# A change to a kernel

A Trainium2 kernel in Tile. Each change is traced through the code before it is run; then its result is given, and at the end why.

## The inputs

From the reference program:

~~~python
D_MODEL = 2048
BATCH = 1
SEQ = 256
DEPTH = 2
GRID_W = 64
CTX_LEN = 256
N_MIXERS = 4
NORM_EPS = 1e-6
POOL_WINDOWS = (2, 4, 8, 16)
POOL_GROUP = D_MODEL // len(POOL_WINDOWS)
NA_HEAD_DIM = 64
NA_HEADS = D_MODEL // NA_HEAD_DIM
NA_KH = 8
NA_KW = 16
ROPE_BASE = 10000.0
SG_CHUNK = 128
SG_WIDTH = D_MODEL
SG_GROUPS = 16
RW_HEAD_DIM = 64
RW_HEADS = D_MODEL // RW_HEAD_DIM
RW_DECAY_LORA = max(32, int(round(1.8 * D_MODEL ** 0.5 / 32)) * 32)
RW_ICLR_LORA = max(32, int(round(1.8 * D_MODEL ** 0.5 / 32)) * 32)
RW_GATE_LORA = max(32, int(round(0.6 * D_MODEL ** 0.8 / 32)) * 32)
RW_GN_EPS = 64e-5
D_FF = 5504
kernel_name = "hybrid_pool_natten_gmlp_rwkv7_dit"
~~~

The reference program's inputs, by name, type and shape:

~~~text
x: float32 [1, 256, 2048]
c: float32 [1, 2048]
ctx: float32 [1, 256, 2048]
c_ctx: float32 [2048]
norm1_g: float32 [2, 2048]
norm2_g: float32 [2, 2048]
w_mod: float32 [2, 2048, 12288]
b_mod: float32 [2, 12288]
ffn_w_gate: float32 [2, 2048, 5504]
ffn_w_up: float32 [2, 2048, 5504]
ffn_conv_w: float32 [2, 3, 5504]
ffn_conv_b: float32 [2, 5504]
ffn_w_down: float32 [2, 5504, 2048]
final_norm_g: float32 [2048]
pool_w: float32 [1, 4, 512, 512]
pool_b: float32 [1, 2048]
pool_scale: float32 [1, 2048]
na_w_qkv: float32 [1, 2048, 6144]
na_rpb: float32 [1, 32, 15, 31]
na_w_o: float32 [1, 2048, 2048]
sg_w_in: float32 [0, 2048, 4096]
sg_b_in: float32 [0, 4096]
sg_norm_g: float32 [0, 2048]
sg_w_s: float32 [0, 16, 128, 128]
sg_b_s: float32 [0, 16, 128]
sg_w_o: float32 [0, 2048, 2048]
rw_mu: float32 [0, 2, 6, 2048]
rw_w_rkv: float32 [0, 3, 2048, 2048]
rw_w0: float32 [0, 2, 2048]
rw_w1: float32 [0, 2, 2048, 96]
rw_w2: float32 [0, 2, 96, 2048]
rw_a0: float32 [0, 2, 2048]
rw_a1: float32 [0, 2, 2048, 96]
rw_a2: float32 [0, 2, 96, 2048]
rw_g1: float32 [0, 2048, 256]
rw_g2: float32 [0, 256, 2048]
rw_k_k: float32 [0, 2048]
rw_k_a: float32 [0, 2048]
rw_r_k: float32 [0, 32, 64]
rw_ln_g: float32 [0, 2048]
rw_ln_b: float32 [0, 2048]
rw_w_o: float32 [0, 2048, 2048]
~~~

## The kernel

This version passes the check below. Parts that the changes do not touch are left out, as marked.

~~~python
from contextlib import ExitStack
import numpy as np
import concourse.bass as bass
import concourse.tile as tile
from concourse import mybir
from concourse.masks import make_identity
from concourse._compat import with_exitstack
F32 = mybir.dt.float32
F32R = mybir.dt.float32r
AF = mybir.ActivationFunctionType
ALU = mybir.AluOpType
AX = mybir.AxisListType
PSUM = bass.MemoryType.PSUM
P = 128
D = 2048
KT = D // P
T = 256
F = 5504
NF = F // P
H = 32
W = 64
EPS = 1e-6
MASKED = -1.0e30
PAD = 8
POOL_WINDOWS = (2, 4, 8, 16)
NS = 8
NC = 6
LEAD = 18
RATE = 20
PMAX = 30
PACE = 3.5
NRH = 3
GATES = (16, 22)
_VEC = [
# ... lines 35 to 40 left out
_OFF = {}
# ... lines 42 to 45 left out
NVEC = _n
@with_exitstack
def kernel_body(ctx: ExitStack, tc: tile.TileContext, xT, cxT, wmod, wg, wu, wd, wp,
                         wq, wv, wo, vec, cc, rope, inv, strips, out):
    nc = tc.nc
    main = ctx.enter_context(tc.tile_pool(name="main", bufs=1))
    wst = ctx.enter_context(tc.tile_pool(name="wst", bufs=3))
    whp = ctx.enter_context(tc.tile_pool(name="whp", bufs=3))
    ap0 = ctx.enter_context(tc.tile_pool(name="ap0", bufs=1))
    pp = ctx.enter_context(tc.tile_pool(name="pp", bufs=1, space=PSUM))
    nbank = [None]
    def bank(tag, name):
        if tag == "d" and nbank[0] is not None:
            nbank[0] += 1
            if nbank[0] % 4 == 0:
                tag = "m"
        return pp.tile([P, 512], F32, tag=tag, bufs={"gu": 4, "d": 3, "m": 1}[tag], name=name)
    def flat(a):
        return a.rearrange("p s t -> p (s t)")
    vt = main.tile([P, NVEC], F32, name="vt")
    nc.sync.dma_start(vt, vec)
    def V(name):
        a, b = _OFF[name]
        return vt[:, a:b]
    ones = main.tile([P, P], F32, name="ones")
    nc.gpsimd.memset(ones, 1.0)
    minus_half = main.tile([P, 4], F32, name="minus_half")
    nc.gpsimd.memset(minus_half, -0.5)
    ident = main.tile([P, P], F32, name="ident")
    make_identity(nc, ident)
    sc2 = main.tile([P, KT, 2], F32, name="sc2")
    nc.sync.dma_start(sc2, cc)
    nc.scalar.activation(sc2, sc2, AF.Silu)
    hl = main.tile([P, KT, T], F32, name="hl")
# ... lines 80 to 82 left out
    RING = {"wst": 3, "wm": 2, "wa": 1}
    rooms = ["wst"] * 3 + ["wm"] * 2 + ["wa"]
    def lend(ks):
        rooms[:] = [r for r in rooms if r in RING or r in ks] + [k for k in ks if k not in rooms]
    def stage(name):
        r = rooms.pop(0)
        rooms.append(r)
        if r in RING:
            return wst.tile([P, 1024], F32, tag=r, bufs=RING[r], name=name)
        return ap0.tile([P, 1024], F32, tag=f"A{r}", name=name)
    LAST = [None]
    def load(src, cols, name):
        ts = []
        for j in range(0, cols, 1024):
            n = min(1024, cols - j)
            t = stage(f"{name}_{j}")
            LAST[0] = nc.sync.dma_start(t[:, :n], src(j, j + n)).ins
            ts.append((t, n))
        return ts
    def split(ts, name, share=0):
        parts = []
        for j, (t, n) in enumerate(ts):
            turn[0] += 1
            pools = [whp] * 3 + extra
            pool = pools[turn[0] % len(pools)]
            hi = pool.tile([P, 1024], F32R, tag="wh", name=f"{name}h{j}")
            lo = pool.tile([P, 1024], F32R, tag="wl", name=f"{name}l{j}")
            with ExitStack() as behind:
                for ins in hold:
                    behind.enter_context(tc.issue_after(ins))
                nc.scalar.copy(hi[:, :n], t[:, :n])
                eng = nc.gpsimd if share and turn[0] % share == 0 else nc.vector
                eng.tensor_tensor(lo[:, :n], t[:, :n], hi[:, :n].bitcast(F32), op=ALU.subtract)
            parts.append((hi, lo))
        return parts
    def ld(src, name, share=0):
        return split(load(lambda a, b: src[:, a:b], 2048, name), name, share)
    modT = {}
    both = (0, 1)
    def by_row(ps, at):
        return ps.rearrange("p (i j c) -> p i c j", i=4, j=4)[:, :, at : at + 2, :]
    def finish_mod(l, ch, mt):
        which, q = divmod(ch, 4)
        mt2 = flat(mt)
        nc.vector.tensor_tensor(mt2, mt2, V(f"bm_{l}")[:, 8 * ch : 8 * ch + 8], op=ALU.add)
        if which in (1, 4):
            nc.vector.scalar_tensor_tensor(mt2, mt2, 1.0, V(f"g{1 if which == 1 else 2}_{l}")[:, 8 * q : 8 * q + 8],
                                           op0=ALU.add, op1=ALU.mult)
        modT[l, ch] = mt
    def mod_pe(chs, sc, pool):
        ps = bank("m", f"mod{chs[0]}")
        for c, ch in enumerate(chs):
            for g in range(4):
                ts = load(lambda a, b: wmod[0, ch, g, :, a:b], 2048, f"wm0_{ch}_{g}")
                for j in range(4):
                    at = 32 * (4 * g + j) + 30 - 2 * c
                    nc.tensor.matmul(ps[32 * j : 32 * j + 32, :], sc[:, at : at + 32],
                                     ts[j // 2][0][:, 512 * (j % 2) : 512 * (j % 2) + 512],
                                     start=(c == 0 and g == 0), stop=(ch == chs[-1] and g == 3),
                                     tile_position=(0, 32 * j))
                if ch == chs[-1] and g == 3:
                    ev = pool.tile([P, 512], F32, tag="t2", name=f"modev{ch}")
# ... lines 145 to 147 left out
        with tc.high_priority() if ch in (0, 4, 8, 16) else ExitStack():
# ... lines 149 to 151 left out
            for c, ch in enumerate(chs):
                r = main.tile([P, 4, 2], F32, name=f"modT0_{ch}")
                nc.vector.tensor_reduce(out=r, in_=by_row(p2, 2 * c), axis=AX.X, op=ALU.add)
                finish_mod(0, ch, r)
    m0 = main.tile([P, 4, 4, 2], F32, name="modT0")
    for q in range(4):
        modT[0, 20 + q] = m0[:, q]
    m1 = main.tile([P, 24, 4, 2], F32, name="modT1")
    for ch in range(24):
        modT[1, ch] = m1[:, ch]
    def mod_pieces(pool):
        sums = pool.tile([P, 32, 16], F32, name="modr")
# ... lines 164 to 166 left out
        def fold(acc, at, name):
            t = f0.tile([P, 512], F32, tag="t2", name=f"modu_{name}")
            nc.vector.transpose(t, acc)
            ins = nc.vector.tensor_reduce(out=sums[:, at], in_=t.rearrange("p (k r) -> p k r", r=32), axis=AX.X,
                                          op=ALU.add)
            folded[:] = [ins.ins]
        tags = ["wm"] * 2
        def staged(name):
            tags.append(tags.pop(0))
            if tags[-1] == "macc":
                return pool.tile([P, 1024], F32, tag="macc", bufs=1, name=name)
            return wst.tile([P, 1024], F32, tag="wm", bufs=RING["wm"], name=name)
        def sums_of(name):
            return wst.tile([P, 1024], F32, tag="wa", bufs=1, name=name).rearrange("p (s n) -> p s n", s=2)
# ... lines 181 to 211 left out
        def second_gates():
# ... lines 213 to 228 left out
            for k in range(0, KT, 2):
# ... lines 230 to 235 left out
                yield 1.5
            tags.append("macc")
        def spread(lo, n, c, name):
            with tc.high_priority():
# ... lines 240 to 260 left out
    def M(l, which, k, s):
        return modT[l, which * 4 + k // 4][:, k % 4, s : s + 1]
    class Norm:
        def __init__(self, streams, pool, name, ends=1):
            self.streams, self.pool, self.name, self.ends = streams, pool, name, ends
            self.n = T * len(streams)
            self.acc = None
            self.last = []
        def add(self, h_of, k):
            sq = self.pool.tile([P, 512], F32, tag="t2", name=f"{self.name}q{k}")
            with self.urgent(k):
                for s in self.streams:
                    nc.scalar.activation(sq[:, T * s : T * s + T], h_of(s)[:, k, :], AF.Square)
                if k >= KT - self.ends:
                    self.last.append(sq)
                elif self.acc is None:
                    self.acc = sq
                else:
                    nc.vector.tensor_tensor(self.acc[:, : self.n], self.acc[:, : self.n], sq[:, : self.n], op=ALU.add)
        def urgent(self, k):
            return tc.high_priority() if self.ends > 1 and k >= KT - self.ends - 1 else ExitStack()
        def totals(self):
            nj = self.n // P
            sqs = [self.acc] + self.last
            na = len(sqs)
            ps = bank("d", f"{self.name}s")
            for i, sq in enumerate(sqs):
# ... lines 288 to 290 left out
            v = main.tile([P, 4], F32, name=f"{self.name}v")[:, :nj]
# ... lines 292 to 294 left out
        def power(self, v):
            nc.gpsimd.tensor_tensor(v, v, minus_half[:, : v.shape[1]], op=ALU.pow)
        def spread(self, v, js, pb):
            dg = self.pool.tile([P, 512], F32, tag="t2", name=f"{self.name}d{js[0]}")
            for i, j in enumerate(js):
                nc.vector.tensor_scalar(dg[:, P * i : P * i + P], ident, v[:, j : j + 1], None, op0=ALU.mult)
            n = P * len(js)
            nc.tensor.matmul(pb[:, :n], ones, dg[:, :n], start=True, stop=True)
            return pb
        def rstd(self):
            v = self.totals()
            self.power(v)
            return self.spread(v, range(self.n // P), bank("d", f"{self.name}b"))
        def each(self):
            with tc.high_priority():
                v = self.totals()
                for i in range(0, self.n // P, 2):
                    self.power(v[:, i : i + 2])
                return [self.spread(v, range(i, i + 2), bank("d", f"{self.name}b{i}")) for i in range(0, self.n // P, 2)]
    A = {}
    def normalise(l, which, h_of, streams, rstd, pool, ks=range(KT), keep=A):
        for k in ks:
            a = ap0.tile([P, 2, 2, T], F32R, tag=f"A{k}", name=f"A{k}_{l}_{which}")
            y = pool.tile([P, 2, T], F32, tag="t2", name=f"nrm{l}{which}{k}")
            for s in streams:
# ... lines 320 to 322 left out
                nc.scalar.activation(a[:, 0, s, :], y[:, s], AF.Identity, bias=M(l, which, k, s))
                if l == 0 and k % 2 and k < 12:
                    nc.scalar.activation(y[:, s], y[:, s], AF.Identity, bias=M(l, which, k, s))
                    nc.gpsimd.tensor_tensor(a[:, 1, s, :], y[:, s], a[:, 0, s, :].bitcast(F32), op=ALU.subtract)
# ... lines 327 to 329 left out
            keep[k] = a
            if l == 1 and k == 1:
                hold[:] = [ins.ins]
    chunks = [list(range(f, min(f + 4, NF))) for f in range(0, NF, 4)]
    v_first = []
    with ExitStack() as ph0:
        p0 = ph0.enter_context(tc.tile_pool(name="p0", bufs=1, reuse_waits="tile"))
        f0 = ph0.enter_context(tc.tile_pool(name="f0", bufs=6, reuse_waits="tile"))
        hc = p0.tile([P, KT, T], F32, name="hc")
        away = ph0.enter_context(tc.tile_pool(name="away", bufs=1, space=bass.MemoryType.DRAM))
        home = [away.tile([P, 4, 2, T], F32, name=f"home{g}") for g in range(4)]
        def h_of(s):
            return hc if s else hl
        def act_tile(name, dt):
            return f0.tile([P, 2, 512], dt, tag="act", bufs=7, name=name)
        PART = {}
        wsh = p0.tile([P, 2, NS, 2], F32, name="wsh")
        def late(f):
            res = []
            for q in range(2):
# ... lines 350 to 352 left out
                else:
                    with ExitStack() as now:
                        if f == NC:
                            now.enter_context(tc.high_priority())
                        r = f0.tile([P, 512], F32, tag="t2", name=f"late{f}_{q}")
                        nc.vector.tensor_tensor(r, HELD[f, q], late_norm[0], op=ALU.mult)
                for s in both:
                    v = r[:, T * s : T * s + T]
                    nc.scalar.activation(v, v, AF.Identity, bias=wsh[:, q, f, s : s + 1])
                res.append(r)
            return res
        def gate0(f, pg, pu):
            g1 = f0.tile([P, 2, T], F32, tag="t2", name=f"g1_{f}")
# ... lines 366 to 371 left out
            sg = f0.tile([P, 512], F32, tag="t2", name=f"sg_{f}")
            nc.scalar.activation(sg, flat(g1), AF.Silu)
            nc.vector.tensor_tensor(sg, sg, pu, op=ALU.mult)
            if f == NS - 1:
                a = mp.tile([P, 2, 512], F32R, tag="macc", bufs=1, name=f"act_{f}")
# ... lines 377 to 384 left out
        HELD = {}
        late_norm = []
        with ExitStack() as phs:
            st = phs.enter_context(tc.tile_pool(name="st", bufs=2, reuse_waits="tile"))
            sc = st.tile([P, 32 * KT + 30], F32, bufs=1, name="sc")
# ... lines 390 to 398 left out
            rs1 = st.tile([P, 512], F32, bufs=1, name="rs1")
            nc.scalar.copy(rs1, pr)
            n2 = Norm(both, p0, "n2")
            n2.acc = p0.tile([P, 512], F32, name="n2acc")
            nc.gpsimd.memset(n2.acc, 0.0)
            n2.pool = f0
            WP = T + 2 * PAD
            pads = []
            for j in range(2):
                t = st.tile([P, 2, WP], F32, bufs=1, name=f"pad{j}")
                nc.gpsimd.memset(t, 0.0)
                pads.append(t)
            shs = []
            for j in range(2):
                t = st.tile([P, 158], F32, bufs=1, name=f"sh{j}")
                nc.gpsimd.memset(t, 0.0)
                shs.append(t)
            READY = set()
            shifted = []
            added = []
            def shifts(g):
                READY.add(g)
                v = shs[g % 2][:, 30:].rearrange("p (k c) -> p k c", c=32)
                shifted[:] = [nc.vector.tensor_copy(v[:, :, 0:2], modT[0, 12 + g]).ins]
            def mods():
                for g in range(4):
                    for chs in ([g, 4 + g], [8 + g], [16 + g], [12 + g]) if g else ([4], [0], [8], [16], [12]):
                        yield from mod_pe(chs, sc, f0)
                    shifts(g)
            pump0 = mods()
            done = [0]
            def need(n):
                while done[0] < n:
                    next(pump0, None)
                    done[0] += 1
            STEPS = (9, 9, 9, 9, 13, 13, 17, 17)
            def windows(pad, win, name):
                src, w = pad, 1
                while w < win:
                    n = WP - 2 * w + 1
                    if w == 1:
                        dst = st.tile([P, 2, WP], F32, tag="ws", name=name)[:, 0 : pad.shape[1]]
                    nc.vector.tensor_tensor(dst[:, :, :n], src[:, :, :n], src[:, :, w : w + n], op=ALU.add)
                    src, w = dst, 2 * w
                return src, PAD - win // 2
            def pooled(pf, pad, inv_t, win, name):
                src, o = windows(pad, win, name)
                for s in both:
                    nc.gpsimd.tensor_tensor(pf[:, s, :], src[:, s, o : o + T], inv_t, op=ALU.mult)
                nc.vector.tensor_tensor(pf, pf, pad[:, :, PAD : PAD + T], op=ALU.subtract)
            def parts_of(pf, k):
                ph = ap0.tile([P, 2, 2, T], F32R, tag=f"A{k}", name=f"ph{k}")
                nc.scalar.copy(ph[:, 0], pf)
                nc.vector.tensor_tensor(ph[:, 1], pf, ph[:, 0].bitcast(F32), op=ALU.subtract)
                return ph
            def pool_mm(ps, parts, pa, i, m):
                hi, lo = parts[i // 2]
                c = 512 * (i % 2) + P * m
                rh, rl = flat(pa[i][:, 0]), flat(pa[i][:, 1])
                nc.tensor.matmul(ps, hi[:, c : c + P], rh, start=(i == 0), stop=False)
                nc.tensor.matmul(ps, hi[:, c : c + P], rl, start=False, stop=False)
                nc.tensor.matmul(ps, lo[:, c : c + P], rh, start=False, stop=(i == 3))
            def mixer(g):
                win = POOL_WINDOWS[g]
                inv_t = st.tile([P, T], F32, bufs=1, tag="inv", name=f"inv{g}")
                nc.sync.dma_start(inv_t, inv[:, g, :])
                gsc = st.tile([P, 8], F32, bufs=1, name=f"gsc{g}")
                gbi = st.tile([P, 8], F32, bufs=1, name=f"gbi{g}")
                pa = []
                banks = []
                if g == 0:
                    z = ap0.tile([P, 1024], F32, tag="A6", name="z")[:, 0:T]
                    one = pads[1][:, 0:1]
                    nc.gpsimd.memset(one[:, :, PAD : PAD + T], 1.0)
                    src, o = windows(one, win, "wz")
                    nc.vector.tensor_tensor(z, src[:, 0, o : o + T], inv_t, op=ALU.mult)
                    nc.vector.tensor_scalar(z, z, -1.0, None, op0=ALU.add)
                    pfs = []
                    for k in range(4):
                        if k % 2 == 0:
                            room = ap0.tile([P, 2, 2, T], F32, tag=f"A{4 + k // 2}", name=f"pf{k}")
                        pad = pads[k % 2]
                        for s in both:
                            nc.vector.tensor_tensor(pad[:, s, PAD : PAD + T], h_of(s)[:, k, :], rs1[:, T * s : T * s + T],
                                                    op=ALU.mult)
                        pfs.append(room[:, k % 2])
                        pooled(pfs[k], pad, inv_t, win, f"ws{k}")
                    yield
                    parts = ld(wp[0], "wp0")
                    yield
                    for k in range(4):
                        for s in both:
                            v = pfs[k][:, s, :]
                            nc.scalar.activation(v, v, AF.Copy, scale=M(0, 1, k, s))
                            nc.vector.scalar_tensor_tensor(v, z, M(0, 0, k, s), v, op0=ALU.mult, op1=ALU.add)
                        pa.append(parts_of(pfs[k], k))
                    yield
                    banks = [bank("gu", f"pm0_{m}") for m in range(4)]
                    for i in range(4):
                        for m in range(4):
                            pool_mm(banks[m], parts, pa, i, m)
                for i in range(4 if g else 0):
                    k = 4 * g + i
                    pad = pads[k % 2]
                    y = f0.tile([P, 2, T], F32, tag="t2", name=f"py{k}")
                    for s in both:
                        nc.vector.scalar_tensor_tensor(y[:, s], h_of(s)[:, k, :], M(0, 1, k, s), rs1[:, T * s : T * s + T],
                                                       op0=ALU.mult, op1=ALU.mult)
                        nc.scalar.activation(pad[:, s, PAD : PAD + T], y[:, s], AF.Identity, bias=M(0, 0, k, s))
                    pf = f0.tile([P, 2, T], F32, tag="t2", name=f"pf{k}")
                    pooled(pf, pad, inv_t, win, f"ws{k}")
                    pa.append(parts_of(pf, k))
                    if i == 3:
                        parts = ld(wp[g], f"wp{g}")
                    yield
                nc.vector.tensor_tensor(gsc, modT[0, 8 + g].rearrange("p i s -> p (i s)"), V("ps")[:, 8 * g : 8 * g + 8],
                                        op=ALU.mult)
                nc.vector.tensor_tensor(gbi, gsc, V("pb")[:, 8 * g : 8 * g + 8], op=ALU.mult)
                for m in range(4):
                    if banks:
                        ps = banks[m]
                    else:
                        ps = bank("d", f"pm{g}_{m}")
                        for i in range(4):
                            pool_mm(ps, parts, pa, i, m)
                    k = 4 * g + m
                    y = f0.tile([P, 2, T], F32, tag="t2", name=f"pz{k}")
                    for s in both:
                        j = 2 * m + s
                        v = ps[:, T * s : T * s + T]
                        if g == 0 and s == 0:
                            nc.vector.tensor_scalar(y[:, s], v, gsc[:, j : j + 1], gbi[:, j : j + 1],
                                                    op0=ALU.mult, op1=ALU.add)
                        else:
                            nc.scalar.activation(y[:, s], v, AF.Identity, scale=gsc[:, j : j + 1], bias=gbi[:, j : j + 1])
                        eng = nc.vector if g == 0 and s == 0 else nc.gpsimd
                        eng.tensor_tensor(h_of(s)[:, k, :], h_of(s)[:, k, :], y[:, s], op=ALU.add)
                    if g:
                        n2.add(h_of, k)
                    if m % 2:
                        yield
                for i in range(4):
                    k = 4 * g + i
                    a = ap0.tile([P, 2, 2, T], F32R, tag=f"A{k}", name=f"Ad{k}")
                    for s in both:
                        nc.scalar.activation(a[:, 0, s, :], h_of(s)[:, k, :], AF.Copy, scale=M(0, 4, k, s))
                        nc.vector.scalar_tensor_tensor(a[:, 1, s, :], h_of(s)[:, k, :], M(0, 4, k, s),
                                                       a[:, 0, s, :].bitcast(F32), op0=ALU.mult, op1=ALU.subtract)
                    A[k] = a
                    if i == 1:
                        yield
                yield
                for m in range(0 if g else 4):
                    n2.add(h_of, m)
                yield
            sums = []
            def early_shifts(g, c, sh, ts):
                pw = bank("d", f"pw{g}_{c}")
                for i in range(4):
                    at = 32 * i + 30 - 2 * c
                    for jj, (t, n) in enumerate(ts):
                        w = t.rearrange("p (f c) -> p f c", c=512)
                        nc.tensor.matmul(pw[32 * i : 32 * i + 32, 256 * jj : 256 * jj + 256], sh[:, at : at + 32],
                                         w[:, :, P * i : P * i + P], start=True, stop=True, tile_position=(0, 32 * i))
                if (g, c) == (0, 0):
                    sums[:] = [act_tile("shsum", F32)[:, 0]]
                    nc.scalar.copy(sums[0], pw)
                    return
                old = sums[0]
                if (g, c) == (3, 0):
                    sums[0] = flat(st.tile([P, 2, WP], F32, tag="ws", name="shlast"))[:, 0:512]
                nc.vector.tensor_tensor(sums[0], old, pw, op=ALU.add)
            def partial(g, sh, between):
                step = 0
                c = 0
                for fa in range(0, NS, 4):
                    for q, (nm, wsrc) in enumerate((("g", wg), ("u", wu))):
                        if step:
                            ahead.clear()
                        if ahead:
                            ts, parts = ahead
                        else:
                            ts = load(lambda a, b: wsrc[0, fa + a // 512 : fa + b // 512, :, 512 * g : 512 * g + 512]
                                      .rearrange("f p c -> p f c"), 2048, f"wc{nm}{g}_{fa}")
                            parts = split(ts, f"wc{nm}{g}_{fa}")
                        for j in range(4):
                            f = fa + j
                            between(2 * step)
                            if j == (3 if fa == 0 and q == 0 else 0):
                                need(20 * g + 21)
                                assert g in READY
                                early_shifts(g, c, sh, ts)
                            if f >= NC:
                                if g == 0:
                                    HELD[f, q] = bank("gu", f"c{nm}_{f}")
                                ps = HELD[f, q]
                                first, final = g == 0, g == 3
                            else:
                                ps = bank("d", f"c{nm}{g}_{f}")
                                first = final = True
                            hi, lo = parts[j // 2]
                            for i in range(4):
                                o = 512 * (j % 2) + P * i
                                xh, xl = flat(A[4 * g + i][:, 0]), flat(A[4 * g + i][:, 1])
                                nc.tensor.matmul(ps, hi[:, o : o + P], xh, start=(first and i == 0), stop=False)
                                nc.tensor.matmul(ps, hi[:, o : o + P], xl, start=False, stop=False)
                                ins = nc.tensor.matmul(ps, lo[:, o : o + P], xh, start=False, stop=(final and i == 3))
                                if i == 1:
                                    between(2 * step + 1)
                            step += 1
                            first_tile.append(ins.ins)
                            if f >= NC:
                                continue
                            if g == 0:
                                if q == 0:
                                    PART[f] = act_tile(f"part{f}", F32)
                                nc.scalar.copy(PART[f][:, q], ps)
                            else:
                                ins = nc.vector.tensor_tensor(PART[f][:, q], PART[f][:, q], ps, op=ALU.add)
                                if g == 3:
                                    added.append(ins.ins)
                        c += 1
                        if g < 3 or q == 0:
                            continue
                        p2 = bank("d", f"pt{fa}")
                        for i in range(4):
                            nc.tensor.transpose(p2[:, P * i : P * i + P], sums[0][:, P * i : P * i + P], ident)
                        for qq in range(2):
                            nc.vector.tensor_reduce(out=wsh[:, qq, fa : fa + 4, :], in_=by_row(p2, fa + 2 * qq), axis=AX.X,
                                                    op=ALU.add)
            lend(range(7, KT))
            ahead = []
            first_tile = []
            first = mix = mixer(0)
            for n in (0, 8, 11, 13, 17, 17, 17):
                need(n)
                if n == 17 and not ahead:
                    ahead.append(load(lambda a, b: wg[0, a // 512 : b // 512, :, 0:512].rearrange("f p c -> p f c"), 2048,
                                      "wcg0_0"))
                elif len(ahead) == 1:
                    ahead.append(split(ahead[0], "wcg0_0"))
                next(mix)
            rstd = None
            BACK = {(2, 31): range(4, 8), (3, 9): range(8, 12), (3, 17): ()}
            for g in range(4):
                lend((range(8, KT), [*range(12, KT), *range(4)], range(8), range(4, 12))[g])
                mix = mixer(g + 1) if g < 3 else None
                todo = [20 * g + 20 + n for n in STEPS] if g < 3 else []
                last = [14]
                F = {}
                rstd = n2.acc
                def between(half):
                    if g or half > 1:
                        with tc.issue_after(first_tile[0]) if (g, half) == (0, 2) else ExitStack():
                            need(min(20 * g + LEAD + RATE * (half + 1) // 32, 20 * g + LEAD + PMAX))
                    if (g, half) == (0, 4):
                        next(first)
                    if (g, half) in BACK:
                        lend(BACK[g, half])
                    if g == 3 and half == NRH:
                        n2.total = n2.totals()
                        n2.power(n2.total)
                    if g == 3 and half == NRH + 1:
                        nc.scalar.copy(rstd, n2.spread(n2.total, range(4), bank("d", "n2b")))
                        late_norm.append(rstd)
                    if todo and done[0] > todo[0] and half >= last[0] + 2:
                        last[0] = half
                        todo.pop(0)
                        next(mix)
                    k = (half - NRH - 1) // 2
                    if g == 3 and 0 <= k < 12 and (half - NRH) % 2:
                        with ExitStack() as behind:
                            for ins in shifted + added[-2:-1]:
                                behind.enter_context(tc.issue_after(ins))
                            normalise(0, 3, h_of, both, rstd, f0, range(k, k + 1), keep=F)
                    e = (half - 14) // 2
                    if g == 3 and half % 2 == 0 and 0 <= e < 8:
                        with tc.issue_after(LAST[0]):
                            nc.sync.dma_start(home[e // 2][:, :, e % 2], h_of(e % 2)[:, 4 * (e // 2) : 4 * (e // 2) + 4, :])
                    if g == 3 and half in GATES:
                        e = GATES.index(half)
                        acts[e], _ = gate0(e, *late(e))
                partial(g, shs[g % 2], between)
                for n in todo:
                    need(n)
                    next(mix)
            need(81)
            nbank[0] = 0
            A.update(F)
        whx = ph0.enter_context(tc.tile_pool(name="whx", bufs=1, reuse_waits="tile"))
        mp = ph0.enter_context(tc.tile_pool(name="mp", bufs=1, reuse_waits="tile"))
        quad = mp.tile([P, 4, 32], F32, name="quad")
        extra.append(whx)
        pieces = mod_pieces(mp)
        owed = [0.0]
        scaled = [False]
        kept = [False]
        unscaled = [3]
        def part():
            cost = next(pieces, 1e9)
            if cost == "scaled":
                scaled[0] = True
            elif cost == "kept":
                kept[0] = unscaled[0] > 0
            else:
                owed[0] -= cost
        def pump():
            rooms[:] = ["wst"] * 3
            owed[0] += PACE
            while owed[0] > 0.0 and not kept[0]:
                part()
        def gu_mm(ps, parts, ks):
            for k in ks:
                hi, lo = parts[k // 8]
                c = P * (k % 8)
                xh, xl = flat(A[k][:, 0]), flat(A[k][:, 1])
                nc.tensor.matmul(ps, hi[:, c : c + P], xh, start=(k == 0), stop=False)
                nc.tensor.matmul(ps, hi[:, c : c + P], xl, start=False, stop=False)
                nc.tensor.matmul(ps, lo[:, c : c + P], xh, start=False, stop=(k == KT - 1))
        def gu0(f):
            res = []
            both_parts = []
            for nm, wsrc in (("g", wg), ("u", wu)):
                parts = ld(wsrc[0, f], f"w{nm}0_{f}")
                if f > NS:
                    pump()
                ps = bank("gu", f"{nm}0_{f}")
                gu_mm(ps, parts, range(12 if f == NS else KT))
                res.append(ps)
                both_parts.append(parts)
            for ps, parts in zip(res, both_parts) if f == NS else ():
                gu_mm(ps, parts, range(12, KT))
            return res
        n3 = Norm(both, f0, "n3", 2)
        def down0(c, fs, acts, after=None):
            n = len(fs)
            last = c == len(chunks) - 1
            while c > 2 and not scaled[0]:
                part()
            for mg in range(4):
                parts = split(load(lambda a, b: wd[0, mg, :, fs[0] + a // 512 : fs[0] + b // 512, :], 512 * n, f"wd0_{c}_{mg}"),
                              f"wd0_{c}_{mg}")
                if c > 0:
                    pump()
                for m in range(4):
                    ps = bank("d", f"d0_{c}_{mg}_{m}")
                    for i in range(n):
                        hi, lo = parts[i // 2]
                        o = 512 * (i % 2) + P * m
                        xh, xl = acts[i]
                        nc.tensor.matmul(ps, hi[:, o : o + P], xh, start=(i == 0), stop=False)
                        nc.tensor.matmul(ps, hi[:, o : o + P], xl, start=False, stop=False)
                        nc.tensor.matmul(ps, lo[:, o : o + P], xh, start=False, stop=(i == n - 1))
                    k = 4 * mg + m
                    if last:
                        with n3.urgent(k):
                            for s in both:
                                nc.vector.scalar_tensor_tensor(h_of(s)[:, k, :], ps[:, T * s : T * s + T], M(0, 5, k, s),
                                                               h_of(s)[:, k, :], op0=ALU.mult, op1=ALU.add)
                        n3.add(h_of, k)
                    else:
                        y = f0.tile([P, 2, T], F32, tag="t2", name=f"dy{c}_{k}") if c else None
                        for s in both:
                            v = ps[:, T * s : T * s + T]
                            if c == 0:
                                nc.scalar.copy(h_of(s)[:, k, :], v)
                                continue
                            if scaled[0]:
                                nc.scalar.activation(y[:, s], v, AF.Copy, scale=M(0, 5, k, s))
                            else:
                                nc.scalar.copy(y[:, s], v)
                            nc.gpsimd.tensor_tensor(h_of(s)[:, k, :], h_of(s)[:, k, :], y[:, s], op=ALU.add)
                if after is not None:
                    after()
            unscaled[0] -= 1
            kept[0] = kept[0] and unscaled[0] > 0
        r6 = late(NC)
        normalise(0, 3, h_of, both, rstd, f0, range(12, KT))
        res = gu0(NS)
        acts[NC], sg = gate0(NC, *r6)
        rest = [e for e in range(NS) if e not in acts]
        def more():
            e = rest.pop(0) if rest else None
            if e is not None:
                acts[e], _ = gate0(e, *late(e))
        while rest and rest[0] < 4:
            more()
        down0(0, chunks[0], [acts[f] for f in chunks[0]], more)
        while rest:
            more()
        acts[NS], sg = gate0(NS, *res)
        for c, fs in enumerate(chunks):
            if c < 2:
                continue
            fs = [f for f in fs if f > NS]
            for f in fs:
                acts[f], sg = gate0(f, *gu0(f))
            down0(c - 1, chunks[c - 1], [acts[f] for f in chunks[c - 1]])
        prev = (len(chunks) - 1, chunks[-1], [acts[f] for f in chunks[-1]])
        down0(*prev)
        for _ in pieces:
            pass
        rooms.extend(["wm"] * 2 + ["wa"])
        extra.clear()
        rstd = [r[:, 0:T] for r in n3.each()]
        _values(bank, nc, ld, A, wv, 0, lambda ks: normalise(1, 0, h_of, both, rstd, f0, ks), v_first)
        hold.clear()
    tail = _attention(tc, ap0, bank, ld, A, M, hl, wq, wv, wo, rope, strips, ident, v_first)
    with ExitStack() as ph2:
        f1 = ph2.enter_context(tc.tile_pool(name="f1", bufs=8, reuse_waits="tile"))
        whx = ph2.enter_context(tc.tile_pool(name="whx1", bufs=3, reuse_waits="tile"))
        extra.extend([whx] * 3)
        def h_lat(s):
            return hl
        n4 = Norm((0,), f1, "n4", 2)
        for k in range(KT):
            n4.add(h_lat, k)
        rstd = n4.each()[0]
        B = {}
        def norm_b(ks):
            for k in ks:
                a = ap0.tile([P, 2, 2, T], F32R, tag=f"A{k}", name=f"B{k}")[:, 0]
                y = f1.tile([P, 512], F32, tag="t2", name=f"nrmB{k}")[:, 0:T]
                nc.vector.scalar_tensor_tensor(y, hl[:, k, :], M(1, 4, k, 0), rstd[:, 0:T], op0=ALU.mult, op1=ALU.mult)
                nc.scalar.activation(a[:, 0], y, AF.Identity, bias=M(1, 3, k, 0))
                if k % 2:
                    z = f1.tile([P, 512], F32, tag="t2", name=f"nrmBz{k}")[:, 0:T]
                    nc.scalar.activation(z, y, AF.Identity, bias=M(1, 3, k, 0))
                    nc.gpsimd.tensor_tensor(a[:, 1], z, a[:, 0].bitcast(F32), op=ALU.subtract)
                else:
                    ins = nc.vector.scalar_tensor_tensor(a[:, 1], y, M(1, 3, k, 0), a[:, 0].bitcast(F32),
                                                         op0=ALU.add, op1=ALU.subtract)
                B[k] = a
                if k == 9:
                    hold[:] = [ins.ins]
        def gu1(f):
            res = []
            pre = None
            if f == 0:
                pre = [load(lambda a, b: w[1, f][:, a:b], 2048, f"w{nm}1_{f}") for nm, w in (("g", wg), ("u", wu))]
                for q, ts in enumerate(pre):
                    first = split(ts[:1], f"w{q}1_{f}_0")
                    hold[:] = [tail]
                    pre[q] = first + split(ts[1:], f"w{q}1_{f}_1")
                    hold.clear()
                norm_b(range(KT))
            elif f == 2:
                hold.clear()
            for q, (nm, wsrc) in enumerate((("g", wg), ("u", wu))):
                parts = pre[q] if pre else ld(wsrc[1, f], f"w{nm}1_{f}", 2 if f % 4 > 1 else 0)
                ps = bank("gu", f"{nm}1_{f}")
                for j, (hi, lo) in enumerate(parts):
# ... lines 851 to 853 left out
                    for k in range(8 * j, 8 * j + 8):
                        c = P * (k % 8)
                        nc.tensor.matmul(ps[:, T:], lo[:, c : c + P], B[k][:, 0], start=False, stop=(k == KT - 1))
                res.append(ps)
            return res
        def gate1(f, banks):
            res = []
            for nm, ps in zip("gu", banks):
                e = f1.tile([P, 512], F32, tag="t2", name=f"e{nm}_{f}")[:, 0:T]
                nc.scalar.copy(e, ps[:, T:])
                nc.vector.tensor_tensor(e, e, ps[:, :T], op=ALU.add)
                res.append(e)
            pg, pu = res
            g1 = f1.tile([P, 512], F32, tag="t2", name=f"g1b_{f}")[:, 0:T]
# ... lines 868 to 872 left out
            sg = f1.tile([P, 512], F32, tag="t2", name=f"sgb_{f}")[:, 0:T]
            nc.scalar.activation(sg, g1, AF.Silu)
            nc.vector.tensor_tensor(sg, sg, pu, op=ALU.mult)
            a = f1.tile([P, 2, T], F32R, tag="act", bufs=8, name=f"actb_{f}")
# ... lines 877 to 879 left out
        def final_gain(k):
            nc.scalar.activation(hl[:, k, :], hl[:, k, :], AF.Copy, scale=V("fg")[:, k : k + 1])
        n5 = Norm((0,), f1, "n5", 2)
        def down1(c, fs, acts, after=None):
            n = len(fs)
            last = c == len(chunks) - 1
            for mg in range(4):
                parts = split(load(lambda a, b: wd[1, mg, :, fs[0] + a // 512 : fs[0] + b // 512, :], 512 * n, f"wd1_{c}_{mg}"),
                              f"wd1_{c}_{mg}")
                for m in range(4):
# ... lines 890 to 911 left out
                    else:
                        y = f1.tile([P, 2, T], F32, tag="t2", name=f"dy1_{c}_{k}")
                        nc.scalar.activation(flat(y), ps, AF.Copy, scale=M(1, 5, k, 0))
                        for q in range(2):
                            nc.gpsimd.tensor_tensor(hl[:, k, :], hl[:, k, :], y[:, q], op=ALU.add)
                    if after is not None and 4 * mg + m == 1:
                        after()
        prev = None
        for c, fs in enumerate(chunks):
            acts = []
            def gate(f, banks):
                acts.append(gate1(f, banks))
            for f in fs:
                banks = gu1(f)
                if prev is None or f != fs[-1]:
                    gate(f, banks)
            if prev is not None:
                down1(*prev, lambda: gate(f, banks))
            prev = (c, fs, acts)
# ... lines 931 to 934 left out
        rs = f1.tile([P, 2, T], F32, tag="t2", name="rs5")
# ... lines 936 to 944 left out
def _values(bank, nc, ld, A, wv, g, before, pv):
    pv.extend(bank("gu", f"v{g}_{i}") for i in range(4))
    for kg in range(4):
        parts = ld(wv[g, kg], f"wv{g}_{kg}")
        if before is not None:
            before(range(4 * kg, 4 * kg + 4))
        for i in range(4):
# ... lines 952 to 961 left out
def _attention(tc, ap0, bank, ld, A, M, hl, wq, wv, wo, rope, strips, ident, v_first):
    nc = tc.nc
    def hi_of(k):
        return A[k][:, 0].rearrange("p s t -> p (s t)")
    def lo_of(k):
        return A[k][:, 1].rearrange("p s t -> p (s t)")
    with ExitStack() as es:
        op = es.enter_context(tc.tile_pool(name="op", bufs=1, reuse_waits="tile"))
        at = es.enter_context(tc.tile_pool(name="at", bufs=2, reuse_waits="tile"))
        rp = op.tile([P, 2, T], F32, name="rp")
        nc.sync.dma_start(rp, rope)
        sts = []
        for j in range(2):
            t = op.tile([P, 10 * W], F32, name=f"strip{j}")
            nc.gpsimd.memset(t, 0.0)
            sts.append(t)
        qzs = []
        for j in range(2):
            t = op.tile([P, 2, T], F32R, name=f"qz{j}")
            nc.gpsimd.memset(t.bitcast(F32), 0.0)
            qzs.append(t)
        O = {}
        perm = list(range(16, 32)) + list(range(16))
        def rot(x, name):
            sh = at.tile([P, T], F32, tag="rot", bufs=1, name=name)
            nc.vector.stream_shuffle(sh, x, perm)
            nc.gpsimd.tensor_tensor(sh, sh, rp[:, 1, :], op=ALU.mult)
            nc.vector.tensor_tensor(x, x, rp[:, 0, :], op=ALU.mult)
            nc.vector.tensor_tensor(x, x, sh, op=ALU.add)
        def v_group(g):
            if g == 0:
                pv = v_first
            else:
                pv = []
                _values(bank, nc, ld, A, wv, g, None, pv)
            v = at.tile([P, 4, 512], F32, tag="v", name=f"vt{g}")
            for i in range(4):
                nc.scalar.copy(v[:, i, :], pv[i])
            return v
        KEYS = {}
        def kq_tile(m):
# ... lines 1003 to 1013 left out
            kt = at.tile([P, 512], F32, tag="kt", bufs=1, name=f"kt{m}")
            nc.scalar.copy(kt, ps)
            rot(kt[:, :T], f"rk{m}")
            ks = at.tile([P, 2, 512], F32R, tag="ks", name=f"ks{m}")
# ... lines 1018 to 1032 left out
            qt = at.tile([P, T], F32, tag="qt", bufs=1, name=f"qt{m}")
# ... lines 1034 to 1036 left out
            qd = at.tile([P, 2, T], F32R, tag="qd", name=f"qd{m}")
# ... lines 1038 to 1045 left out
        def scores(m, b, r):
# ... lines 1047 to 1059 left out
            sb = at.tile([P, 512], F32, tag="sb", bufs=3, name=f"sb{h}_{r}")
            nm = at.tile([P, 1], F32, tag="nm", name=f"nm{h}_{r}")
# ... lines 1062 to 1064 left out
            sm = at.tile([P, 1], F32, tag="sm", name=f"sm{h}_{r}")
# ... lines 1066 to 1069 left out
        def turned(m, b, r, sb, pt):
            pT = bank("d", f"pT{2 * m + b}_{r}")
            for j in range(4):
                nc.tensor.transpose(pT[:, P * j : P * j + P], sb[:, P * j : P * j + P], ident)
            nc.vector.tensor_copy(pt[:, :, P * r : P * r + P], pT.rearrange("p (j q) -> p j q", j=4))
        def attend(m, v, vc):
            pts = [None, None]
            def finish():
                po = bank("d", f"o{m}")
                for j in range(4):
                    for b in range(2):
                        c = vc + 64 * b
                        nc.tensor.matmul(po[64 * b : 64 * b + 64, :T], v[:, j, c : c + 64], pts[b][:, j, :],
                                         start=(j == 0), stop=(j == 3), tile_position=(0, 64 * b))
                O[m] = op.tile([P, T], F32, name=f"O{m}")
                nc.scalar.copy(O[m], po[:, :T])
            probs = {}
            for i in range(6):
                if i == 1 and ending:
                    ending.pop()()
                if 2 <= i:
                    b, r = divmod(i - 2, 2)
                    if r == 0:
                        pts[b] = at.tile([P, 4, T], F32, tag="pt", name=f"pt{2 * m + b}")
# ... lines 1094 to 1098 left out
                if i == 5:
                    ending.append(finish)
                yield
        ending = []
        queue = []
        def step():
            while queue:
                try:
                    next(queue[0])
                    return
                except StopIteration:
                    queue.pop(0)
        for g in range(4):
            v = v_group(g)
            for j in range(4):
                m = 4 * g + j
                for i, _ in enumerate(kq_tile(m)):
                    if i == 4 and m:
                        queue.append(attend(m - 1, *prev))
                    step()
                prev = v, P * j
        queue.append(attend(KT - 1, *prev))
        X = {}
        def x_tile(k):
            a = ap0.tile([P, 2, 2, T], F32R, tag=f"A{k}", name=f"oA{k}")[:, 0]
            nc.scalar.copy(a[:, 0], O[k])
            nc.vector.tensor_tensor(a[:, 1], O[k], a[:, 0].bitcast(F32), op=ALU.subtract)
            X[k] = a
# ... lines 1127 to 1140 left out
        def o_end(ps, m):
            for q in range(1 if m == KT - 1 else 2):
                ins = nc.vector.scalar_tensor_tensor(hl[:, m, :], ps[:, T * q : T * q + T], M(1, 2, m, 0), hl[:, m, :],
                                                     op0=ALU.mult, op1=ALU.add)
            return ins.ins
# ... lines 1146 to 1149 left out
        for m in range(2):
            parts = ld(wo[m], f"wo{m}")
            ps = bank("gu", f"op{m}")
            early.append((ps, parts))
            for ks in (range(4), range(4, 8), range(8, 12), range(12, KT - 2)):
                o_mm(ps, parts, ks)
                if len(ks) == 4:
                    step()
        while queue:
# ... lines 1159 to 1164 left out
        for m in range(KT):
            if m < len(early):
                o_end(early[m][0], m)
                continue
# ... lines 1169 to 1175 left out
def _cm(v):
    v = np.asarray(v)
    v = v.reshape(v.shape[:-1] + (v.shape[-1] // P, P))
    return np.moveaxis(v, -1, 0)
# ... lines 1180 to 1189 left out
    inv = np.zeros((P, 4, T), np.float32)
# ... lines 1191 to 1195 left out
def _strips(rpb):
    col = np.arange(W)
    start = np.clip(col - 8, 0, W - 16)
    ok = (col[None, :] >= start[:, None]) & (col[None, :] < start[:, None] + 16)
    dc = np.clip(col[None, :] - col[:, None], -15, 15) + 15
    dr = np.arange(6)[None, :] + 5 - np.arange(2)[:, None]
    s = rpb[:, dr[:, None, :, None], dc[None, :, None, :]]
    s = np.where(ok[None, None, :, None, :], s, np.float32(MASKED))
    return np.ascontiguousarray(s.reshape(H, P, 6 * W))
def kernel(**inputs):
    import concourse.bacc as _bacc
    from concourse.bass_utils import run_bass_kernel_spmd as _run
    I = {k: np.asarray(v) for k, v in inputs.items()}
    asc = np.ascontiguousarray
    rope, inv = _tables()
    vec = np.zeros((P, NVEC), np.float32)
    def put(name, a):
        s, e = _OFF[name]
        vec[:, s:e] = a.reshape(P, e - s)
    def twice(v):
        return np.repeat(_cm(v).reshape(P, -1, 1), 2, axis=2)
# ... lines 1217 to 1226 left out
    def cols(w):
        n = w.shape[-1] // P
        return asc(w.reshape(KT, P, n, P).transpose(2, 1, 0, 3)).reshape(n, P, KT * P)
    def groups(w):
        n = w.shape[-1] // 512
        return asc(w.reshape(4, 4, P, n, 512).transpose(3, 0, 2, 1, 4)).reshape(n, 4, P, 2048)
# ... lines 1233 to 1247 left out
    aps = {k: nc.dram_tensor(k, a.shape, mybir.dt.from_np(a.dtype), kind="ExternalInput").ap() for k, a in arrays.items()}
    out = nc.dram_tensor("out", (P, KT, T), F32, kind="ExternalOutput").ap()
# ... lines 1250 to 1255 left out
~~~

## The check

Each version is built for the chip and then run in the instruction-level simulator with its race detector on. The run must end, and the outputs must be finite and agree with the reference within bounds. A version can fail by a data race, a semaphore race, a deadlock, NaN or inf, wrong values, a read of memory that it has not written, or a refusal by the build. The simulator fills memory that was never written with NaN and refuses most reads of bytes that still belong to an earlier tile. Tile gives a tile its slot at its first write; tiles of one tag take their slots in the order in which the code first writes them, while other ready work may be reordered; a deadlock over slots is found when the kernel is built. The race detector takes semaphore waits and drains, with what follows from them, as order. Queue order serves between TensorE's matmuls and transposes, except in the row-tile case below; on another engine it does not order a compute instruction's write after an earlier compute instruction's read, whatever the distance. It also counts as data races, when nothing orders them, two engines on one PSUM bank and 32-partition quadrant, reads included; two matmuls from different row tiles of one tiling mode into one bank and quadrant; and two Pool instructions in which different Q7 cores both read or both write the same 16 partitions, the cores being counted from each operand's start partition. A wait on an engine's compute instruction covers its earlier compute instructions. Most reads of SBUF or PSUM bytes last written under another tensor's name are refused, padding included.

## Change 1, to the kernel above

~~~diff
--- before.py
+++ after.py
@@ -631,12 +631,12 @@
             first_tile = []
             first = mix = mixer(0)
             for n in (0, 8, 11, 13, 17, 17, 17):
+                if len(ahead) == 1:
+                    ahead.append(split(ahead[0], "wcg0_0"))
                 need(n)
-                if n == 17 and not ahead:
+                if n == 13:
                     ahead.append(load(lambda a, b: wg[0, a // 512 : b // 512, :, 0:512].rearrange("f p c -> p f c"), 2048,
                                       "wcg0_0"))
-                elif len(ahead) == 1:
-                    ahead.append(split(ahead[0], "wcg0_0"))
                 next(mix)
             rstd = None
             BACK = {(2, 31): range(4, 8), (3, 9): range(8, 12), (3, 17): ()}
~~~

### Trace

1. The diff has one hunk, in the seven-trip warm-up loop over `(0, 8, 11, 13, 17, 17, 17)`.
 - `ahead.append(split(ahead[0], "wcg0_0"))` moves to the head of a trip, before `need(n)`. It touches the `wh`/`wl` tags of `whp`.
 - The guard on the `wcg0_0` load changes from `n == 17 and not ahead` to `n == 13`. It touches two rooms of the `stage` rotation.
 - The `elif` goes. No shape, index or PSUM bank changes.

2. Trips by hand. Before: load in trip 5, split in trip 6. After: trip 4 (n=13) runs `need(13)`, the load, then `next(mix)`. Trip 5 splits, then runs `need(17)`, then `next(mix)`. In trips 6 and 7 `len(ahead)` is 2, so nothing is added. `partial` still unpacks `ts, parts = ahead`. The list holds exactly two entries; this closes.

3. Does the earlier split take a `whp` slot that `wp0` still needs? Each split takes two of three slots (`bufs=3`; lines that could fill `extra` this early are not printed). `wp0` is split in trip 2 and its readers, `pool_mm(banks[m], parts, pa, i, m)`, all come in trip 4 after the third `yield`. The trip 5 split follows those readers, so a reused slot waits only on earlier matmuls. Closed.

4. Are the mixer's modulation values still ready? Trip 4 reads `modT[0, 8 + g]` after `need(13)`, and trip 6 reads `M(0, 4, k, s)` after `need(17)`. The `need` calls are unmoved relative to `next(mix)`. Closed.

5. How long do the raw staged tiles live? The split reads them, but `early_shifts(g, c, sh, ts)` reads them too, as `w = t.rearrange(...)`, moving operand of a matmul. For `fa == 0 and q == 0` that call is at `j == 3`, after `between(6)` and `need(21)`. So the raw tiles must keep their rooms until then. How many stage tiles are written between?

6. Rooms: 3 `wst`, 2 `wm`, 1 `wa` and, from `lend(range(7,KT))`, A7 to A15: 15 rooms, each one slot. `stage` pops the front and appends it. Every `load` of 2048 columns takes two rooms, and each trip through a `mod_pe` channel piece is one such load. The `yield` of `mod_pe` lies in omitted lines; the prefix `need(20 * g + 21)` with `assert g in READY` and five channels of four pieces fits one load per `next`.

7. Passing code for comparison: 17 mod loads and `wp0` take 36 rooms. `wcg0_0` takes indices 36 and 37, that is 6 and 7 modulo 15 if the rotation starts at `wst`: A7 and A8. `lend(range(8, KT))` then drops A7 and leaves 13 rooms ahead of A8. `between(6)` asks for `18 + 20*7//32 = 22`, so loads 18 to 22 take 10 rooms before the read. The tiles are not overtaken.

8. Changed code: 13 mod loads and `wp0` take 28 rooms; `wcg0_0` takes indices 28 and 29, modulo 15 these are 13 and 14: A14 and A15. Loads 14 to 17 in trip 5 take eight rooms: `wst` x3, `wm` x2, `wa`, A7, A8. `lend(range(8, KT))` drops A7; the front is now A9. Load 18 takes A9, A10; load 19 A11, A12; load 20 A13 and A14. Room A14 still belongs to `wcg0_0_0`. Load 20 is requested by `between(3)`, where `18 + 20*4//32 = 20`, before `j == 3`. The start of the rotation does not matter: only 13 other rooms exist and load 20's second tile is the fourteenth after `wcg0_0`.

9. Can reordering free A14? Its tag has one slot (`ap0` has `bufs=1`), so the mod tile waits for the release of `wcg0_0_0`, which waits for all its readers, `early_shifts(0, 0, ...)` included. That matmul reads `shs[0]`, which `shifts(0)` writes from `modT[0, 12]`. Channel 12 is the fifth entry of group 0, and its fourth piece is load 20. Its matmuls must read that tile before `finish_mod` can fill `modT[0, 12]`. So load 20 needs A14, A14 needs `early_shifts`, and `early_shifts` needs load 20. This is a data cycle, not only one of queue order.

10. Load 21 would similarly want A15, held by `wcg0_0_1`, behind the same matmuls. Values would otherwise be the same, and no unordered access is added.

11. The finding is the cycle in step 9, certain on every schedule since it runs through true dependences and a one-slot tag. The forecast is a deadlock over slots, found when the kernel is built.

Verdict before the run: it deadlocks (chance of passing: 4 in 100).

### Result

The version deadlocked.

~~~text
DeadlockException: Deadlock detected!
Tile wm0_12_3_1024_618 (needed by I-619, InstDMACopy from kernel.py::99) is waiting for a slot of tag 'A14' of pool 'ap0' (bufs=1); all of that tag's slots are held by wcg0_0_0_428.
Tile inv2_1623 (needed by I-1624, InstDMACopy from kernel.py::464) is waiting for a slot of tag 'inv' of pool 'st' (bufs=1); all of that tag's slots are held by inv1_918.
Tile wm0_1_0_0_644 (needed by I-645, InstDMACopy from kernel.py::99) is waiting for a slot of tag 'A15' of pool 'ap0' (bufs=1); all of that tag's slots are held by wcg0_0_1024_430.
Tile wm0_5_2_1024_815 (needed by I-816, InstDMACopy from kernel.py::99) is waiting for a slot of tag 'wst' of pool 'wst' (bufs=3); all of that tag's slots are held by wm0_1_0_1024_646, wm0_1_1_0_683, wm0_1_1_1024_685.
Tile wcg0_4_0_845 (needed by I-846, InstDMACopy from kernel.py::99) is waiting for a slot of tag 'wm' of pool 'wst' (bufs=2); all of that tag's slots are held by wm0_1_2_0_709, wm0_1_2_1024_711.
Tile wm0_9_0_0_887 (needed by I-888, InstDMACopy from kernel.py::99) is waiting for a slot of tag 'wa' of pool 'wst' (bufs=1); all of that tag's slots are held by wcu0_0_0_725.
Tile wm0_2_2_0_1416 (needed by I-1417, InstDMACopy from kernel.py::99) is waiting for a slot of tag 'A0' of pool 'ap0' (bufs=1); all of that tag's slots are held by Ad0_558.
Tile wm0_9_0_1024_889 (needed by I-890, InstDMACopy from kernel.py::99) is waiting for a slot of tag 'A8' of pool 'ap0' (bufs=1); all of that tag's slots are held by wcu0_0_1024_727.
Tile wm0_2_2_1024_1418 (needed by I-1419, InstDMACopy from kernel.py::99) is waiting for a slot of tag 'A1' of pool 'ap0' (bufs=1); all of that tag's slots are held by Ad1_563.
Tile wcu1_0_0_1431 (needed by I-1432, InstDMACopy from kernel.py::99) is waiting for a slot of tag 'A2' of pool 'ap0' (bufs=1); all of that tag's slots are held by Ad2_568.
[cut]
~~~

## Trying a fix

Steps 8 to 10 found it: wm0_12_3_1024 waits for A14 held by wcg0_0_0, and wm0_1_0_0 for A15 held by wcg0_0_1024. Both rooms must leave the rotation after the early load; lend(range(8, KT)) returns 14 and 15 at its end.

~~~diff
--- before.py
+++ after.py
@@ -638,4 +638,5 @@
                     ahead.append(load(lambda a, b: wg[0, a // 512 : b // 512, :, 0:512].rearrange("f p c -> p f c"), 2048,
                                       "wcg0_0"))
+                    del rooms[-2:]
                 next(mix)
             rstd = None
~~~

Loads 14 to 17 use eight of the thirteen remaining rooms. After lend drops A7 and appends A14 and A15, twelve rooms precede them; loads 18 to 22 take ten, so early_shifts comes first. wcu0_0 takes the next two and load 23 reuses A14 and A15 afterwards. Every ring slot keeps its count. The changed phase of later rotations might expose another wait, but those raw tiles are read soon after loading, so a pass is likely. Chance of passing: 88 in 100.

The patched version passed the check.

The run confirms that the two deleted rooms break the cycle (the patched version was not run on a chip). The patch cures the fault and keeps the change whole; trips 5 to 7 have 13 rooms instead of 15. "`wcu0_0` takes the next two and load 23 reuses A14 and A15" is false: `between(7)` already asks for 23, so load 23 takes `wa` and A8, and `wcu0_0` takes A14 and A15, still after `early_shifts`.

## Why change 1 failed

The rule that decides the case is that a tile in an `A` tag keeps the tag's one slot until its last reader. It comes from `stage` and `ap0`'s `bufs=1`. In the kernel before the change, load 17 came first, so `wcg0_0` took `A7` and `A8`; load 20 ended only six tiles later and never reached a room still held.

On a chip. The build stops while the instructions are being ordered, so no program exists and nothing reaches a chip.

The trace in hindsight. Steps 8 and 9 decided it, and the message names the predicted tile, tag and holder.

One false detail is in step 10: "held by `wcg0_0_1`". The tile is `wcg0_0_1024`; the waiter on `A15`, `wm0_1_0_0`, is load 21 as said. Step 8 also claims too much in saying that the start of the rotation does not matter: had `wcg0_0_0` been staged in one of the three `wst` slots, load 20's second tile could have taken another slot of that tag once it was released.

Step 6 rested on the left-out `yield` of `mod_pe`, and step 9 partly on left-out evacuation lines. The result settles the first: one load per `next`, with `wm0_12_3` as load 20.

To carry over. When a prefetch is moved earlier in a shared rotation of one-slot rooms, count the tiles staged between it and its last raw reader, here `early_shifts` rather than the split. Then check whether any tile that lands on the held room is needed by that reader.
